# A change to a kernel

A Trainium2 kernel in raw Bass. Each change is traced through the code before it is run; then its result is given, and at the end why.

## The inputs

From the reference program:

~~~python
D_MODEL = 1024
BATCH = 1
SEQ = 512
DEPTH = 2
N_MIXERS = 2
D_FF = 2816
EPS = 1e-6
A_HEADS = 4
A_DK = 128
A_DV = 256
A_QK = A_HEADS * A_DK
A_V = A_HEADS * A_DV
A_CONV = 4
A_CHUNK = 64
A_PROJ = 2 * A_QK + 2 * A_V + 2 * A_HEADS
B_HEADS = 4
B_DH = 128
B_DV = 2 * B_DH
B_QK = B_HEADS * 2 * B_DH
B_V = B_HEADS * B_DV
B_PROJ = 2 * B_QK + B_V
ROPE_THETA = 500000.0
ROPE_DIM = B_DH // 4
Q_BLOCK = 128
N_A = (DEPTH + 1) // 2
N_B = DEPTH // 2
kernel_name = "hybrid_mlstm_diffattn_macaron_adaln"
_drawn_inputs = setup_inputs
def setup_inputs(seed: int = 0) -> dict:
    key = jax.random.key(seed)
    ks = jax.random.split(key, 24)
    f32 = jnp.float32
    def nrm(k, shape, scale):
        return jax.random.normal(k, shape, f32) * scale
    x = nrm(ks[0], (BATCH, SEQ, D_MODEL), 1.0)
    c = nrm(ks[1], (BATCH, D_MODEL), 1.0)
    offs = jax.random.randint(ks[2], (BATCH, 1), 0, 1024, dtype=jnp.int32)
    positions = (offs + jnp.arange(SEQ, dtype=jnp.int32)[None, :]).astype(jnp.int32)
    ada_w = nrm(ks[3], (DEPTH, D_MODEL, 9 * D_MODEL), 0.3 * D_MODEL ** -0.5)
    ada_base = jnp.zeros((DEPTH, 3, 3, D_MODEL), f32).at[:, :, 2, :].set(1.0)
    ada_b = (ada_base + nrm(ks[4], (DEPTH, 3, 3, D_MODEL), 0.02)).reshape(DEPTH, 9 * D_MODEL)
    norm_g = 1.0 + nrm(ks[5], (DEPTH, 3, D_MODEL), 0.02)
    ffn_w13 = nrm(ks[6], (DEPTH, 2, D_MODEL, 2 * D_FF), D_MODEL ** -0.5)
    ffn_w2 = nrm(ks[7], (DEPTH, 2, D_FF, D_MODEL), D_FF ** -0.5)
    a_w_in = nrm(ks[8], (N_A, D_MODEL, A_PROJ), D_MODEL ** -0.5)
    a_conv_w = nrm(ks[9], (N_A, A_CONV, 2 * A_QK), A_CONV ** -0.5)
    a_conv_b = nrm(ks[10], (N_A, 2 * A_QK), 0.02)
    i_bias = nrm(ks[11], (N_A, A_HEADS), 0.1)
    f_bias = jnp.linspace(3.0, 6.0, A_HEADS, dtype=f32)[None, :] + nrm(ks[12], (N_A, A_HEADS), 0.1)
    a_b_if = jnp.concatenate([i_bias, f_bias], axis=-1)
    a_norm_g = 1.0 + nrm(ks[13], (N_A, A_V), 0.02)
    a_w_out = nrm(ks[14], (N_A, A_V, D_MODEL), A_V ** -0.5)
    b_w_in = nrm(ks[15], (N_B, D_MODEL, B_PROJ), D_MODEL ** -0.5)
    b_lam = nrm(ks[16], (N_B, 4, B_DH), 0.1)
    b_norm_g = 1.0 + nrm(ks[17], (N_B, B_DV), 0.02)
    b_w_out = nrm(ks[18], (N_B, B_V, D_MODEL), B_V ** -0.5)
    final_g = 1.0 + nrm(ks[19], (D_MODEL,), 0.02)
    return {"x": x, "c": c, "positions": positions, "ada_w": ada_w, "ada_b": ada_b,
            "norm_g": norm_g, "ffn_w13": ffn_w13, "ffn_w2": ffn_w2,
            "a_w_in": a_w_in, "a_conv_w": a_conv_w, "a_conv_b": a_conv_b, "a_b_if": a_b_if,
            "a_norm_g": a_norm_g, "a_w_out": a_w_out,
            "b_w_in": b_w_in, "b_lam": b_lam, "b_norm_g": b_norm_g, "b_w_out": b_w_out,
            "final_g": final_g}
def setup_inputs(seed=0):
    import zlib
    import numpy as np
    out = dict(_drawn_inputs(seed))
    spreads = {}
    factors = {'a_conv_b': 8.0, 'a_norm_g': 12.773, 'b_norm_g': 23.937, 'final_g': 7.907}
    for name, (base, spread) in spreads.items():
        noise = np.random.default_rng([zlib.crc32(name.encode()), seed]).standard_normal(out[name].shape)
        drawn = base * np.exp(spread * noise) if base else spread * noise
        out[name] = __import__('jax').numpy.asarray(drawn.astype(out[name].dtype))
    for name, factor in factors.items():
        out[name] = (out[name] * factor).astype(out[name].dtype)
    return out
~~~

## The kernel

This version passes the check below. Parts that the changes do not touch are left out, as marked.

~~~python
import math
from contextlib import ExitStack
import numpy as np
import concourse.bass as bass
from concourse import mybir
F32 = mybir.dt.float32
F32R = mybir.dt.float32r
I32 = mybir.dt.int32
ALU = mybir.AluOpType
ACT = mybir.ActivationFunctionType
AX = mybir.AxisListType
P = 128
D = 1024
S = 512
FF = 2816
KT = D // P
FT = FF // P
ST = S // P
HEADS = 4
DK = 128
# ... lines 21 to 23 left out
LAYERS = 2
SUBS = 3 * LAYERS
# ... lines 26 to 31 left out
RAWS = 2
W2_SPLIT = (6, 6, 5, 5)
W2_START = (0, 6, 12, 17)
N13 = 2 * FT
NW2 = 4 * KT
UNITS_A = 8 + 1 + 8 + 8 + 8
UNITS_B = 16 + 8 + 8
# ... lines 39 to 44 stand in the diff
U_F0 = 0
U_A = U_F0 + UNITS[0]
U_F1 = U_A + UNITS_A
U_F2 = U_F1 + UNITS[1]
U_B = U_F2 + UNITS[2]
U_F3 = U_B + UNITS_B
U_FFN = (U_F0, U_F1, U_F2, U_F3)
# ... lines 52 to 76 left out
O_FFN = (O_F0, O_F1, O_F2, O_F3)
# ... lines 78 to 80 left out
SQ_BASE = tuple(sum(SQUARES[:r]) for r in range(SUBS))
ADD_BASE = tuple(SQ_BASE[r] + r for r in range(SUBS))
Q_F0 = 0
Q_A = Q_F0 + KT
# ... lines 85 to 87 left out
Q_B = Q_F2 + 2 * KT
Q_B_OUT = Q_B + 2 * KT
Q_F3 = Q_B_OUT + KT
Q_RESULT = Q_F3 + 2 * KT
Q_IN = (Q_F0, Q_A, Q_F1, Q_F2, Q_B, Q_F3, Q_RESULT)
HALVES = tuple(SQ_BASE[r] - KT * r for r in range(SUBS))
QK_TILE = tuple(8 * (r % 4 // 2) + 2 * (r // 4) + r % 2 for r in range(16))
H2 = S // 2
# ... lines 96 to 102 left out
COLS = {}
# ... lines 104 to 110 left out
def two_pi_parts(step):
    rest, parts = step * TWO_PI, []
    for _ in range(4):
        scale = 2.0 ** (10 - math.floor(math.log2(rest)))
        part = math.floor(rest * scale) / scale
# ... lines 116 to 118 left out
def build_trunk(nc, x_rows, x_cols, c_row, cols, gate_bias, rope_rows, positions, ada, w13, w2, wa, wb, out):
    ctx = ExitStack()
    with ctx:
        def sem(name):
            return ctx.enter_context(nc.semaphore(name))
# ... lines 124 to 137 left out
        mod = at("mod", [P, KT, S], F32, arena_home + 8192)
# ... lines 139 to 146 left out
        rstd = place("rstd", [P, S])
# ... lines 148 to 165 left out
        ones = place("ones", [P, P])
        ident = place("ident", [P, P])
# ... lines 168 to 170 left out
        std_col = place("std_col", [P, ST])
        inv_col = place("inv_col", [P, ST])
# ... lines 173 to 196 left out
        early_ada, x_tok, raw2, raw3 = carve(
            [("early_ada", [P, KT, EARLY, 1024]), ("x_tok", [P, ST, D]), ("raw2", [P, 1024]), ("raw3", [P, 1024])],
# ... lines 199 to 201 left out
        fifth_hi, fifth_lo = [at(f"fifth_{n}", [P, 1024], F32R, region + 65536 + 4096 * i)
                              for i, n in enumerate(("hi", "lo"))]
# ... lines 204 to 207 left out
        t_hi = [at(f"t_hi{i}", [P, KT // 2, H2], F32R, t_home[i][0]) for i in range(4)]
        t_lo = [at(f"t_lo{i}", [P, KT // 2, H2], F32R, t_home[i][1]) for i in range(4)]
        x_copy = nc.dram_tensor("x_copy", (P, KT, S), F32, kind="Internal").ap()
# ... lines 211 to 216 left out
        row_copy = nc.dram_tensor("row_copy", (2, HEADS, S), F32, kind="Internal").ap()
# ... lines 218 to 233 left out
        acc = ctx.enter_context(nc.psum_tensor("acc", [P, 4, S], F32))
        outp = ctx.enter_context(nc.psum_tensor("outp", [P, 2, S], F32))
        stats = ctx.enter_context(nc.psum_tensor("stats", [P, 2, S], F32))
        stat, aux = stats[:, 0, :], stats[:, 1, :]
        cond_bank = outp[:, :, :].rearrange("p a s -> p (a s)")
# ... lines 239 to 244 left out
        out_free = [sem(f"out_free{i}") for i in range(2)]
        sq_done = sem("sq_done")
        sq_added = sem("sq_added")
        stat_done = sem("stat_done")
        std_ready = sem("std_ready")
        rstd_ready = sem("rstd_ready")
        rstd_spread = sem("rstd_spread")
# ... lines 252 to 257 stand in the diff
        g_hi_ready = sem("g_hi_ready")
        g_lo_ready = sem("g_lo_ready")
        full_ready = sem("full_ready")
        whole_ready = sem("whole_ready")
        t_summed = sem("t_summed")
        gap_ready = sem("gap_ready")
        block_whole = sem("block_whole")
        soon_loaded = [sem(f"soon_loaded{i}") for i in range(2)]
# ... lines 266 to 348 left out
        stored = sem("stored")
# ... lines 350 to 354 left out
        def right_sum(t):
            rows, half = ((0, 0), (0, 1), (1, 1), (1, 0))[t]
            return mod[:, rows * KT // 2:(rows + 1) * KT // 2, tok(half)]
        def modulated_home(q, k):
            return mod[:, k % homes(q), :]
        def homes(q):
            return KT if any(Q_IN[n] <= q < Q_IN[n] + 2 * KT for n in N_FFN[1:]) else 4
# ... lines 362 to 371 left out
            p = [n for n in range(3) if LATE_SLICES[n][0] <= sl < LATE_SLICES[n][1]][0]
            return len(FAST_TILES) + sum(len(late_order(n)) for n in range(p)) + late_order(p).index((sl, k))
        def ada_buffer(a):
            return ada_early[a % 2][:, :] if a < len(FAST_TILES) else ada_raw[a % 4]
        def beside_pair(j):
            return [j - 1] if 1 <= j <= len(FAST_TILES) else []
        def tok(half):
# ... lines 379 to 384 stand in the diff
            return (outp, stats) if j % 2 == 0 else (acc[:, 0:2, :], acc[:, 2:4, :])
        def gate_halves(j):
            return fast_banks(j)[0][:, :, 0:H2]
        def up_halves(j):
            return fast_banks(j)[1][:, :, :].rearrange("p a (b s) -> p (a b) s", b=2)
        def fast_raw(j):
            return (1, 0) if j % 2 == 0 else (3, 2)
# ... lines 392 to 404 left out
        def _(sp):
            def load_unit(u, src, n=1024, after=None):
                base, more = u
                if 2 <= base < 4:
                    sp.dma_start(early_raw[base - 2][:, :], src).then_inc(early_raw_loaded[base - 2], 16)
                    return
                if base in (4, 5):
                    sp.wait_ge(lo_ready, base - 4 + 1)
                elif after is not None:
                    sp.wait_ge(lo_ready, after)
                elif base > 5:
                    sp.wait_ge(lo_ready, base + more - RAWS + 1)
                sp.dma_start(raw[base % RAWS][:, 0:n], src).then_inc(raw_loaded[base % RAWS], 16)
            def load_ada(sl, k):
                a = ada_place(sl, k)
                if a >= len(FAST_TILES):
                    sp.wait_ge(ada_used, a - 3)
                elif a >= 2:
                    sp.wait_ge(ada_used, a - 1)
                else:
                    sp.wait_ge(lo_ready, 4)
                sp.dma_start(ada_buffer(a), ada[sl * KT + k])\
# ... lines 427 to 432 left out
            def ffn_fast(p):
                B, W, n = U_FAST[p], W_FFN[p], N_FFN[p]
                def store_x(half):
                    if SOON[p] and half:
                        sp.wait_ge(sq_added, ADD_BASE[n - 1] + 1 + SQUARES[n - 1])
                    else:
                        sp.wait_ge(src_ready, Q_IN[n] + KT * (half + 1))
                    sp.dma_start(x_copy[:, :, tok(half)], x[:, :, tok(half)]).then_inc(x_stored, 16)
                def load_pair(j):
                    for part, buffer in enumerate(fast_raw(j)):
                        if j == SOON[p]:
                            sp.wait_ge(lo_ready, B - (B - 1 - buffer) % RAWS)
                        elif j == SOON[p] + 1:
                            sp.wait_ge(t_lo_ready, 4 * (p + 1))
                        else:
                            sp.wait_ge(lo_ready, B + FAST_SLOTS * (j - 2) + 3)
# ... lines 449 to 475 left out
                sp.wait_ge(unit_done, W)
                sp.dma_start(x[:, :, :], x_copy if p else x_cols).then_inc(x_loaded, 16)
                if p == 2:
                    sp.wait_ge(product_made, FAST_BEFORE[p] + FAST[p])
                    sp.dma_start(pos_i[:, :], positions.broadcast_to([ROPE_DIM, S])).then_inc(pos_loaded, 16)
                if p == 3:
                    with sp.Fori(0, KT - 1) as o:
# ... lines 483 to 490 left out
            def load_soon(p, q):
                sp.wait_ge(act_lo_ready, q + KT)
                for j in range(SOON[p]):
                    for part, first in enumerate((2, 0)):
                        sp.dma_start(soon[:, j, first:first + 2, :].rearrange("p a s -> p (a s)"),
                                     w13[p * N13 + 2 * (PLAIN[p] + j) + part]).then_inc(soon_loaded[j], 16)
            for j in range(ST):
                sp.dma_start(x_tok[:, j, :], x_rows[:, j, :]).then_inc(x_tok_loaded[j], 16)
            sp.dma_start(col[:, :], cols).then_inc(col_loaded, 16)
            for k in range(KT):
                if k < 4:
                    load13(0, k)
                sp.dma_start(early_ada[:, k, :, :], ada[k:k + KT + 1:KT].rearrange("u p n -> p u n"))\
# ... lines 504 to 506 left out
                load_unit((U_A + u, 0), wa[u])
            load_soon(1, Q_A_OUT)
            sp.wait_ge(av_done, HEADS)
            sp.dma_start(cond[:, :], c_row.broadcast_to([P, D])).then_inc(c_loaded, 16)
            ffn_fast(1)
            ffn_fast(2)
            with sp.Fori(0, UNITS_B // 4) as i:
                for k in range(4):
# ... lines 515 to 526 stand in the diff
            pool.memset(mask_st[:, :], 0.0).then_inc(pool_step, 1)
            pool.memset(mask_ts[:, :], 0.0).then_inc(pool_step, 1)
            pool.memset(ones[:, :], 1.0).then_inc(pool_consts, 1)
            pool.memset(eps[:, :], EPS).then_inc(pool_consts, 1)
            pool.wait_ge(pool_step, 3)
            pool.affine_select(out=ident[:, :], in_=ident[:, :], compare_op=ALU.not_equal, fill=1.0,
                               base=0, pattern=[[-1, P]], channel_multiplier=1).then_inc(pool_consts, 1)
            pool.affine_select(out=mask_st[:, :], in_=mask_st[:, :], compare_op=ALU.is_ge, fill=MASKED,
# ... lines 535 to 550 left out
            def spread_row(n, row, dst, ready, loaded):
# ... lines 552 to 554 left out
                pool.dma_start(dst[:, :, :], row_copy[n].unsqueeze(0).broadcast_to([P, HEADS, S])).then_inc(loaded, 16)
            spread_row(0, 4, neg_m, m_rows_ready, neg_m_loaded)
            spread_row(1, 6, exp_m, em_row_ready, exp_m_loaded)
            def whole(p, k):
                pool.wait_ge(act_lo_ready, Q_IN[N_FFN[p]] + 2 * KT)
                pool.tensor_tensor(mod[:, k, :], h_hi[:, k, :].bitcast(F32), h_lo[:, k, :].bitcast(F32), ALU.add)\
# ... lines 561 to 564 left out
        def _(pe):
# ... lines 566 to 581 left out
            def first_group(U, T, n):
# ... lines 583 to 588 left out
                for half in range(2):
                    together = 3 if half else 2
                    side_by_side = KT - 2 if half else KT
                    for k in range(side_by_side):
                        pe.wait_ge(act_lo_ready, Q_IN[n] + 8 * half + k + 1)
# ... lines 594 to 598 left out
                    for s in range(together):
                        for k in range(side_by_side, KT):
                            pe.wait_ge(act_lo_ready, Q_IN[n] + 8 * half + k + 1)
# ... lines 602 to 610 left out
            def out_product(U, T, q, s, k, early=()):
# ... lines 612 to 616 left out
                last = three(acc[:, s, :], *block_of((U + s) % SLOTS, k), *y, k == 0, k == KT - 1)
# ... lines 618 to 625 left out
            def v_half(U, T, first):
                for m in range(4):
# ... lines 628 to 630 left out
                    for tt in range(ST):
                        if m == 0:
                            take_acc(T, first + tt)
                        for k in (2 * m, 2 * m + 1):
                            last = v_product(acc[:, tt, :], tt, k, s)
# ... lines 636 to 638 left out
            def v_product(bank, tt, k, s):
                t, n = slice(tt * P, tt * P + P), k % 2 * 512
                return three(bank, h_hi[:, k, t], h_lo[:, k, t], w_hi[s][:, n:n + 512],
                             w_lo[s][:, n:n + 512], k == 0, k == KT - 1)
            def norm_sum(n, half):
                r = n - 1
                pe.wait_ge(sq_added, ADD_BASE[r] + 1 + (KT if half == 0 else SQUARES[r]))
                pe.matmul(mean_bank(half), ones[:, :], sumsq[:, tok(half)], start=True, stop=True)\
                  .then_inc(stat_done, 1)
            def seven_tiles_sum():
                pe.wait_ge(sq_added, ADD_BASE[SUBS - 1] + KT)
# ... lines 650 to 663 stand in the diff
                        pe.wait_ge(lo_ready, s + 1)
                        pe.wait_ge(x_kept_act, 2 + s // 2)
                    pe.wait_ge(act_lo_ready, k + 1)
                    last = three(acc[:, s, :], *block_of(s, k), h_hi[:, k, :], h_lo[:, k, :], k == 0, k == KT - 1)
                    if k == KT - 1:
                        last.then_inc(unit_done, 1)
                def add_zeros(s, n, alone=False):
                    for i in range(n):
                        pe.matmul(acc[:, s, :], zero[:, 0:P], zero[:, :], start=alone and i == 0,
# ... lines 673 to 693 left out
                for s in range(2):
                    for w in block_of(s, k):
                        pe.matmul(acc[:, s, :], w, h_hi[:, k, :], start=False, stop=False)
                pe.wait_ge(act_lo_ready, k + 1)
                for s in range(2):
                    pe.matmul(acc[:, s, :], block_of(s, k)[0], h_lo[:, k, :], start=False, stop=True)\
# ... lines 700 to 702 left out
            def seven_products(p, j, more=0):
# ... lines 704 to 708 left out
                def term(bank, n, part, hi, lo, start):
                    s = (B + n) % SLOTS
                    for k in range(KT // 2):
                        c = slice(part * 512 + k * P, part * 512 + k * P + P)
# ... lines 713 to 732 left out
                term(gate[:, 1, 0:H2], 0, 0, *block_of_h(0, 0), True).then_inc(tap_ready, 1)
                term(up[:, 1, 0:H2], 0, 1, *factor(T3, 2), True).then_inc(unit_done, 1)
                lows(1)
                pe.wait_ge(tap_done, first + 1)
                term(gate[:, 1, 0:H2], 1, 1, *factor(T2, 3), False).then_inc(tap_ready, 1)
                term(gate[:, 0, 0:H2], 1, 0, *block_of_h(1, 0), False).then_inc(unit_done, 1)
                lows(2)
                pe.wait_ge(tap_done, first + 2)
                term(gate[:, 1, 0:H2], 2, 1, *factor(T1, 1), False).then_inc(tap_ready, 1)
                term(up[:, 0, 0:H2], 2, 0, *factor(T4, 4), False).then_inc(unit_done, 1)
                lows(3)
                pe.wait_ge(tap_done, first + 3)
                term(gate[:, 1, 0:H2], 3, 0, *block_of_h(1, 1), False).then_inc(unit_done, 1)
            def ffn(p):
# ... lines 747 to 760 left out
                def out_tile(j, bank, t, use, more=0, hold=False, between=lambda m: None):
                    pe.wait_ge(out_free[bank], O_FFN[p][bank] + 1 + use + more)
# ... lines 763 to 790 left out
            def out_projection(U, T, O, n, early=()):
                for half in range(2):
                    t = tok(half)
                    for s in range(4, 8):
                        if half and s < 6:
                            pe.wait_ge(out_free[s - 4], O[s - 4] + 1)
# ... lines 797 to 807 left out
            def mixer_a():
# ... lines 809 to 839 left out
                def mix(h, between=()):
# ... lines 841 to 846 left out
                    pe.wait_ge(out_free[0], O_A[0] + h + 1)
                    pe.wait_ge(out_free[1], O_A[1] + h + 1)
# ... lines 849 to 912 left out
            def mixer_b():
# ... lines 914 to 939 left out
                def turn(n):
                    h, i = divmod(n, ST)
                    pe.wait_ge(p_ready, n + 1)
                    pe.wait_ge(out_free[n % 2], O_B[n % 2] + n // 2 + 1)
# ... lines 944 to 947 left out
                def mix(h):
                    for j in range(2):
                        pe.wait_ge(out_free[j], O_B[j] + 1 + 2 * h + 2)
# ... lines 951 to 1020 left out
            pe.wait_ge(rstd_ready, 2)
            pe.matmul(aux[:, :], ones[:, :], rstd[:, :], start=True, stop=True).then_inc(rstd_spread, 2)
            pe.wait_ge(lam_mul_ready, 1)
            pe.matmul(stat[:, 0:2], ones[:, :], lam_mul[:, :], start=True, stop=True).then_inc(lam_sum_done, 1)
# ... lines 1025 to 1035 left out
        def _(act):
            def high_part(base, more=0, n=1024):
# ... lines 1038 to 1049 left out
                act.activation(dst[:, 0:n], src[:, 0:n], ACT.Copy).then_inc(hi_ready, 1)
            def split_high(q, k, t=slice(0, S), bias=None, dst=None):
                act.wait_ge(src_ready, q + 1)
                if bias is None:
                    ins = act.activation(h_hi[:, k, t] if dst is None else dst, buf[k % 2][:, t], ACT.Copy)
                else:
                    ins = act.activation(h_hi[:, k, t], modulated_home(q, k)[:, t], ACT.Identity,
                                         bias=bias[:, k:k + 1])
                ins.then_inc(act_hi_ready, 1)
            def root(n, half):
                act.wait_ge(stat_done, 2 * (n - 1) + half + 1)
                act.activation(rstd[:, tok(half)], mean_bank(half), ACT.Sqrt, bias=eps[:, 0:1], scale=1.0 / D)\
                   .then_inc(std_ready, 1)
            def norm(n, U, last_square, mixer=False):
# ... lines 1064 to 1077 left out
                if mixer:
                    for k in range(KT // 2, KT):
                        act.wait_ge(act_lo_ready, Q_IN[n] + k + 1)
# ... lines 1081 to 1088 left out
            def gate_of(p, f):
# ... lines 1090 to 1093 left out
                act.activation(buf[j][:, :], acc[:, 2 * j, :], ACT.Silu).then_inc(acc_free[2 * j], 1)
            def product_high(p, f):
                j = f % 2
                act.wait_ge(acc_free[2 * j + 1], T_FFN[p][2 * j + 1] + f // 2 + 1)
                act.activation(g_hi[:, f, :], buf[j][:, :], ACT.Copy).then_inc(g_hi_ready, 1)
            def fast_pairs(p):
                B, W, F, c = U_FAST[p], W_FFN[p], FAST_BEFORE[p], PLAIN[p] - 4
                def full_modulated(ks):
                    for k in ks:
                        act.wait_ge(act_lo_ready, Q_IN[N_FFN[p]] + KT + k + 1)
# ... lines 1104 to 1112 left out
                def factor_high(j, n):
# ... lines 1114 to 1118 left out
                    act.activation(slot(w_hi[(B + n) % SLOTS], n), two_factors(p, j, n), ACT.Copy).then_inc(hi_ready, 1)
                def tap(j, n):
# ... lines 1121 to 1123 left out
                    act.activation(dst, gate[:, 1, 0:H2], ACT.Copy).then_inc(tap_done, 1)
                def keep_shared(j):
# ... lines 1126 to 1128 left out
                    act.activation(shared[j % 2][:, :], fast_banks(j)[1][:, 1, 0:H2], ACT.Copy).then_inc(shared_kept, 1)
# ... lines 1130 to 1134 left out
                def fast_high(j):
                    act.wait_ge(product_made, F + j + 1)
                    act.activation(g_hi[:, PLAIN[p] + j, :], buf[j % 2][:, :], ACT.Copy).then_inc(g_hi_ready, 1)
# ... lines 1138 to 1205 left out
            def ffn(p):
# ... lines 1207 to 1219 left out
                def out_tile(o, more=0):
                    for m in range(4):
                        high_part(W + 4 * (o + 1) + m, 8 * more, W2_SPLIT[m] * P)
                    act.wait_ge(out_free[o % 2], O_FFN[p][o % 2] + 1 + o // 2 + 1 + more)
# ... lines 1224 to 1226 left out
                def last_tile(half):
                    bank = 1 - half
                    act.wait_ge(out_free[bank], O_FFN[p][bank] + 1 + KT // 2 + half)
# ... lines 1230 to 1236 left out
            def out_projection(U, T, O, r):
# ... lines 1238 to 1241 left out
                def last_tile(o, half):
                    if half and o < 6:
                        act.wait_ge(out_free[o - 4], O[o - 4] + 2)
# ... lines 1245 to 1250 left out
            def mixer_a():
# ... lines 1252 to 1263 left out
                def o_gate(t):
                    act.wait_ge(unit_done, U + 17 + t + 1)
                    act.activation(a_o[:, t, :], stat[:, :], ACT.Tanh, scale=0.5).then_inc(a_o_ready, 1)
                def decays(h):
# ... lines 1268 to 1270 left out
                    for j in range(ST):
                        u = u_col[:, 4 * j + h:4 * j + h + 1]
                        o = WT_OFF[j]
                        ins = act.activation(a_wt[h % 2][:, o:o + P], buf[h % 2][:, j * P:(j + 1) * P],
                                             ACT.Exp, bias=u)
                        if j < ST - 1:
                            ins = act.activation(a_wt[h % 2][:, o + P:o + S - j * P],
                                                 neg_m[:, h, (j + 1) * P:S], ACT.Exp, bias=u)
                    ins.then_inc(decay_ready, 1)
                def head_square(h):
                    for d in range(2):
                        act.wait_ge(out_free[d], O_A[d] + 1 + h + 1)
# ... lines 1283 to 1289 left out
                def keep_factor(h, bank):
                    act.wait_ge(a_inv_spread, h + 1)
                    act.activation(exp_m[:, h, :], bank, ACT.Copy).then_inc(a_factor_ready, 1)
                v_evac(U + 9, a_v, 0, 0)
                act.wait_ge(m_rows_ready, 1)
                act.activation(rows[:, 6, :], rows[:, 5, :], ACT.Exp, scale=-1.0).then_inc(em_row_ready, 1)
# ... lines 1296 to 1344 left out
            def mixer_b():
                U, T = U_B, T_B
                def keep_qk(t, bank):
                    act.activation(b_qk[:, QK_TILE[t], :], acc[:, bank, :], ACT.Copy,
                                   scale=DK ** -0.5 if QK_TILE[t] < 8 else 1.0).then_inc(acc_free[bank], 1)
# ... lines 1350 to 1379 left out
                def keep_turned(n):
# ... lines 1381 to 1384 left out
                    act.activation(b_at[h % 2][:, 0:i + 1, i * P:(i + 1) * P],
                                   outp[:, n % 2, 0:(i + 1) * P].rearrange("p (j k) -> p j k", k=P), ACT.Copy)\
                       .then_inc(out_free[n % 2], 1)
# ... lines 1388 to 1400 left out
                def keep_factor(h):
                    act.wait_ge(b_inv_spread, h - 1)
                    act.activation(b_qk[:, 9 + 2 * h, :], aux[:, :], ACT.Copy).then_inc(b_factor_ready, 1)
# ... lines 1404 to 1443 left out
            act.activation(cond[:, :], cond_bank, ACT.Copy).then_inc(cond_ready, 1)
# ... lines 1445 to 1449 left out
            act.activation(std_col[:, :], tok_sum[:, :], ACT.Sqrt, bias=eps[:, 0:1], scale=1.0 / D)\
               .then_inc(std_ready, 2)
            def keep_x(k):
                act.wait_ge(x_turned, k + 2)
                act.activation(x[:, k:k + 2, :], acc[:, k % 4:k % 4 + 2, :], ACT.Copy).then_inc(x_kept_act, 1)
            def pool_shift(k):
                n = POOL_SHIFTS.index(k) + 1
                act.wait_ge(shift_product, n)
                act.activation(early_ada[:, k, 0, :], early_ada[:, k, 0, :], ACT.Copy,
# ... lines 1459 to 1464 left out
            def first_split(k):
                act.wait_ge(src_ready, k + 1)
# ... lines 1467 to 1469 left out
            def first_whole(k):
                act.wait_ge(act_lo_ready, k + 1)
                act.activation(mod[:, k, :], stat[:, :], ACT.Identity, bias=ada_v[:, 0, k:k + 1])\
# ... lines 1473 to 1500 left out
            root(SUBS, 0)
            def final_scale(k):
                act.activation(x[:, k, tok(1)], x[:, k, tok(1)], ACT.Copy,
                               scale=col[:, COLS["final_g"] + k:COLS["final_g"] + k + 1]).then_inc(final_scaled, 1)
            for k in range(KT - 1):
                final_scale(k)
            last_square()
            final_scale(KT - 1)
# ... lines 1509 to 1514 stand in the diff
            def link(ins):
                chain[0] += 1
                ins.then_inc(dve_step, 1)
                dve.wait_ge(dve_step, chain[0])
            def colv(name, k, n=1):
                return col[:, COLS[name] + k:COLS[name] + k + n]
            def low_part(base, more=0, n=1024):
# ... lines 1522 to 1525 left out
            def lows(q, bias, make, t=slice(0, S)):
                def low(k):
                    dve.wait_ge(act_hi_ready, q + k + 1)
                    hi = h_hi[:, k, t].bitcast(F32)
                    if bias is None:
                        ins = dve.tensor_tensor(h_lo[:, k, t], buf[k % 2][:, t], hi, ALU.subtract)
                    else:
                        ins = dve.scalar_tensor_tensor(out=h_lo[:, k, t], in0=modulated_home(q, k)[:, t],
                                                       scalar=bias[:, k:k + 1], in1=hi,
                                                       op0=ALU.add, op1=ALU.subtract)
                    ins.then_inc(act_lo_ready, 1)
# ... lines 1537 to 1543 left out
            def inverse_rms(n, half):
                dve.wait_ge(std_ready, 2 * n + half + 1)
                dve.reciprocal(rstd[:, tok(half)], rstd[:, tok(half)]).then_inc(rstd_ready, 1)
            def soon_sums(p, j, n):
                done = 3 * (FAST_BEFORE[p] + j)
                if n == 0:
                    dve.wait_ge(soon_loaded[j], 32 * uses_soon(p))
                    dve.tensor_tensor(soon[:, j, 4:6, :], soon[:, j, 1:3, :],
                                      soon[:, j, 0:1, :].broadcast_to([P, 2, 512]), ALU.add).then_inc(sums_ready, 1)
# ... lines 1553 to 1556 left out
            def norm(n, U, update=None, add=None, mixer=False):
# ... lines 1558 to 1582 left out
                def modulated(k, half):
                    if k == 0:
                        dve.wait_ge(rstd_ready, 2 * n + half + 1)
# ... lines 1586 to 1589 left out
                    if mixer and half and k == KT // 2 + 1:
                        dve.wait_ge(src_ready, Q_IN[n] + KT + KT // 2)
                        dve.tensor_tensor(right_sum(T1), right_sum(T1), right_sum(T3), ALU.subtract)\
                           .then_inc(t_summed, 1)
                    dve.scalar_tensor_tensor(out=modulated_home(Q_IN[n], k)[:, tok(half)], in0=x[:, k, tok(half)],
                                             scalar=scale_col[:, k:k + 1], in1=rstd[:, tok(half)],
                                             op0=ALU.mult, op1=ALU.mult).then_inc(src_ready, 1)
# ... lines 1597 to 1671 left out
            def fast_pairs(p):
# ... lines 1673 to 1684 left out
                def right_sums_soon():
                    shift = ada_v[:, 3 * N_FFN[p], :]
                    dve.wait_ge(act_lo_ready, Q_IN[N_FFN[p]] + 2 * KT)
                    dve.wait_ge(t_summed, 4 * p + 1)
                    dve.wait_ge(gap_ready, uses_soon(p))
                    for k in range(KT // 2):
                        ins = dve.scalar_tensor_tensor(out=mod[:, k, tok(1)], in0=mod[:, KT // 2 + k, tok(1)],
                                                       scalar=shift_gap[:, k:k + 1], in1=mod[:, k, tok(1)],
                                                       op0=ALU.add, op1=ALU.subtract)
                    ins.then_inc(t_summed, 1)
                    dve.wait_ge(t_summed, 4 * p + 2)
                    for k in range(KT // 2):
                        row = KT // 2 + k
                        ins = dve.scalar_tensor_tensor(out=mod[:, row, tok(1)], in0=mod[:, row, tok(1)],
                                                       scalar=shift[:, row:row + 1], in1=mod[:, k, tok(0)],
                                                       op0=ALU.add, op1=ALU.add)
                    ins.then_inc(t_summed, 1)
# ... lines 1702 to 1705 left out
                def right_low(i):
# ... lines 1707 to 1709 left out
                    if t == T2:
                        ins = dve.scalar_tensor_tensor(out=t_lo[t][:, :, :], in0=right_sum(t), scalar=-1.0, in1=hi,
                                                       op0=ALU.mult, op1=ALU.subtract)
                    else:
                        ins = dve.tensor_tensor(t_lo[t][:, :, :], right_sum(t), hi, ALU.subtract)
                    ins.then_inc(t_lo_ready, 1)
# ... lines 1716 to 1908 left out
            def mixer_a():
# ... lines 1910 to 1916 left out
                for t in range(8):
# ... lines 1918 to 1923 left out
                    for back in range(1, TAPS):
                        ins = dve.scalar_tensor_tensor(out=y[:, back:S], in0=p[:, 0:S - back],
# ... lines 1926 to 1929 left out
                    ins.then_inc(acc_free[t % 4], 1)
# ... lines 1931 to 1938 left out
                dve.tensor_copy(R[1], aux[32:32 + HEADS, :]).then_inc(dve_step, 1)
                dve.tensor_copy(R[2], aux[96:96 + HEADS, :]).then_inc(dve_step, 1)
                dve.tensor_copy(R[0], aux[64:64 + HEADS, :]).then_inc(dve_step, 1)
# ... lines 1942 to 1973 left out
                def weights(h):
# ... lines 1975 to 1981 left out
                    for j in range(1, ST):
# ... lines 1983 to 1987 left out
                        ins = dve.tensor_tensor(a_ws[h % 2][:, n:], w,
# ... lines 1989 to 1991 left out
                    ins.then_inc(weights_summed, 1)
                def divisor(h):
# ... lines 1994 to 1999 left out
                    dve.tensor_tensor(rstd[:, :], aux[:, :], rstd[:, :], ALU.max).then_inc(den_read, 1)
                    dve.wait_ge(den_read, h + 1)
                    link(dve.reciprocal(sq[:, :], rstd[:, :]))
                def heads_out(h):
                    dve.wait_ge(av_done, h + 1)
                    for d in range(2):
                        dve.tensor_tensor(a_h[:, 2 * h + d, :], outp[:, d, :], sq[:, :], ALU.mult)\
                           .then_inc(out_free[d], 1)
# ... lines 2008 to 2056 left out
                def make(t):
# ... lines 2058 to 2062 left out
                    dve.scalar_tensor_tensor(out=buf[t % 2][:, :], in0=a_o[:, t, :],
                                             scalar=ag_col[:, t:t + 1], in1=exp_m[:, h, :],
                                             op0=ALU.mult, op1=ALU.mult).then_inc(src_ready, 1)
# ... lines 2066 to 2116 left out
            def mixer_b():
# ... lines 2118 to 2164 left out
                def inverse(h):
                    cs = slice(ST * h, ST * h + ST)
                    dve.wait_ge(b_std_ready, h + 1)
                    if h < 2:
                        dve.reciprocal(b_qk[:, 9 + 2 * h, :], b_qk[:, 9 + 2 * h, :]).then_inc(b_factor_ready, 1)
# ... lines 2170 to 2175 left out
                def make(t):
# ... lines 2177 to 2180 left out
                    dve.scalar_tensor_tensor(out=buf[t % 2][:, :], in0=b_o[:, t, :],
                                             scalar=bg_col[:, t % 2:t % 2 + 1], in1=b_qk[:, 9 + 2 * h, :],
                                             op0=ALU.mult, op1=ALU.mult).then_inc(src_ready, 1)
# ... lines 2184 to 2247 left out
            for k in range(2):
                dve.wait_ge(x_turned, k + 1)
                dve.tensor_copy(x[:, k, :], acc[:, k, :]).then_inc(x_kept_dve, 1)
            dve.wait_ge(pool_consts, 5)
            dve.wait_ge(std_ready, 2)
            link(dve.reciprocal(inv_col[:, :], std_col[:, :]))
            dve.tensor_tensor(rstd[:, :].rearrange("p (j k) -> p j k", k=P),
                              ident[:, :].unsqueeze(1).broadcast_to([P, ST, P]),
                              inv_col[:, :].unsqueeze(2).broadcast_to([P, ST, P]), ALU.mult)\
               .then_inc(rstd_ready, 2)
# ... lines 2258 to 2265 left out
            def first_scale(k):
                dve.wait_ge(early_loaded[k], 16)
                ada_tile(early_ada[:, k, 1, :], cond_bank, scale_col[:, k:k + 1], scale_summed,
                         scale=colv("norm_g", k), onto=gate_col[:, k:k + 1])
# ... lines 2270 to 2273 left out
            def first_modulated(k):
                dve.wait_ge(scale_summed, k + 1)
                if k == 0:
                    dve.wait_ge(rstd_spread, 2)
# ... lines 2278 to 2285 left out
                dve.scalar_tensor_tensor(out=stat[:, :], in0=x[:, k, :], scalar=scale_col[:, k:k + 1],
                                         in1=aux[:, :], op0=ALU.mult, op1=ALU.mult).then_inc(src_ready, 1)
# ... lines 2288 to 2294 left out
            def last_whole(k, n):
                dve.wait_ge(act_lo_ready, k + n)
                dve.tensor_tensor(mod[:, k:k + n, :], h_hi[:, k:k + n, :].bitcast(F32),
# ... lines 2298 to 2309 left out
            for j in range(2):
                dve.memset(outp[:, j, 0:1], 0.0).then_inc(out_free[j], 1)
# ... lines 2312 to 2318 left out
            norm(5, U_F3, *mixer_b(), mixer=True)
            update, add = ffn(3)
            inverse_rms(SUBS, 0)
            dve.wait_ge(rstd_ready, 2 * SUBS + 1)
            for k in range(KT):
                dve.scalar_tensor_tensor(out=x[:, k, tok(0)], in0=x[:, k, tok(0)],
                                         scalar=colv("final_g", k), in1=rstd[:, tok(0)],
# ... lines 2326 to 2342 stand in the diff
def v_units(w):
    return w.reshape(4, 2, P, 2, 512).transpose(3, 0, 2, 1, 4).reshape(8, P, 1024)
def columns(v):
    return v.reshape(-1, P).T
def kernel(**inputs):
    import concourse.bacc as bacc
    from concourse.bass_utils import run_bass_kernel_spmd
    a = {k: np.asarray(v) for k, v in inputs.items()}
    gates = np.zeros((D, P), np.float32)
# ... lines 2352 to 2356 left out
    cols = np.concatenate([
        columns(a["ada_b"]), columns(a["norm_g"]), columns(a["final_g"]),
        a["a_conv_w"][0].reshape(TAPS, 8, P).transpose(2, 1, 0).reshape(P, 32),
        columns(a["a_conv_b"][0]), columns(a["a_norm_g"][0]), columns(a["b_norm_g"][0]),
        a["b_lam"][0].T], axis=1)
    inv_freq = (ROPE_THETA ** (-np.arange(0, ROPE_DIM, 2, dtype=np.float64) / ROPE_DIM)).astype(np.float32)
    rope_rows = np.stack([np.concatenate([inv_freq, inv_freq]),
                          np.repeat(np.array([-1.0, 1.0], np.float32), HALF)], axis=1)
    arrays = {
        "x_rows": a["x"][0].reshape(ST, P, D).transpose(1, 0, 2),
        "x_cols": a["x"][0].T.reshape(KT, P, S).transpose(1, 0, 2),
        "c_row": a["c"],
        "cols": cols,
        "gate_bias": a["a_b_if"][0].reshape(2, HEADS).T,
        "rope_rows": rope_rows,
        "positions": a["positions"],
        "ada": a["ada_w"].reshape(LAYERS, D, 9, KT, P).transpose(0, 2, 3, 4, 1).reshape(SLICES * KT, P, D),
        "w13": a["ffn_w13"].reshape(4, KT, P, 2, FT, P).transpose(0, 4, 3, 2, 1, 5).reshape(4 * N13, P, D),
        "w2": a["ffn_w2"].reshape(4, FT, P, KT, P).transpose(0, 3, 2, 1, 4).reshape(4 * KT, P, FF),
        "wa": np.concatenate([tiles(w_in[:, 0:1024]), tiles(gates), v_units(w_in[:, 1024:2048]),
                              tiles(w_in[:, 2048:3072]), tiles(a["a_w_out"][0])]),
        "wb": np.concatenate([qk[0:4], v[0:4], qk[4:16], v[4:8], tiles(a["b_w_out"][0])]),
    }
    nc = bacc.Bacc("TRN2", target_bir_lowering=False, num_devices=1, dynamic_dma_scratch_size=1024)
# ... lines 2381 to 2387 stand in the diff
~~~

## The check

Each version is built for the chip and then run in the instruction-level simulator with its race detector on. The run must end, and the outputs must be finite and agree with the reference within bounds. A version can fail by a data race, a semaphore race, a deadlock, NaN or inf, wrong values, a read of memory that it has not written, or a refusal by the build. The simulator fills memory that was never written with NaN and refuses most reads of bytes that still belong to an earlier tile.

## Change 1, to the kernel above

~~~diff
--- before.py
+++ after.py
@@ -39,6 +39,7 @@
 PLAIN = (4, 2, 4, 2)
 FAST = tuple(FT - n for n in PLAIN)
 FAST_SLOTS = 4
+ROW_PARTS = (slice(0, 3 * P), slice(3 * P, 6 * P), slice(6 * P, 8 * P))
 SOON = tuple(4 - n for n in PLAIN)
 PAIR_LOADS = tuple((n - m) // 2 for n, m in zip(FAST, SOON))
 UNITS = tuple(2 * n + FAST_SLOTS * m + NW2 for n, m in zip(PLAIN, FAST))
@@ -252,6 +253,9 @@
         scale_ready = sem("scale_ready")
         gate_ready = sem("gate_ready")
         final_scaled = sem("final_scaled")
+        inv_ready = sem("inv_ready")
+        out_turned = sem("out_turned")
+        row_scaled = [sem(f"row_scaled{j}") for j in range(2)]
         src_ready = sem("src_ready")
         act_hi_ready = sem("act_hi_ready")
         act_lo_ready = sem("act_lo_ready")
@@ -379,6 +383,9 @@
             return slice(half * H2, (half + 1) * H2)
         def head_bank(h, d):
             return outp[:, d, :] if h == HEADS - 1 else (stat, aux)[d][:, :]
+        def row_bank(j, part):
+            return (aux, outp[:, 1, :])[j] if part == 2 else acc[:, 2 * part + j, :]
+        out_rows = mod[:, 0:4, :].rearrange("p (j a) s -> p j (a s)", j=2)
         def mean_bank(half):
             return aux[:, 0:H2] if half == 0 else stat[:, H2:S]
         def fast_banks(j):
@@ -515,12 +522,17 @@
                     load_unit((U_B + k, 4 * i), wb[4 * i + k])
             load_soon(3, Q_B_OUT)
             ffn_fast(3)
-            for half in range(2):
-                for k, n in ((0, 4), (4, 2), (6, 2)):
-                    sp.wait_ge(src_ready, Q_IN[SUBS] + 8 * half + k + n)
-                    sp.dma_start(out[k:k + n, :, tok(half)].rearrange("k p s -> p k s"),
-                                 x[:, k:k + n, tok(half)]).then_inc(stored, 16)
-            sp.wait_ge(stored, 16 * 6)
+            by_feature = out[0].rearrange("(k p s) -> k p s", k=KT, p=P)
+            by_token = out[1].rearrange("(j p d) -> j p d", j=2, p=P)
+            for k, n in ((0, 4), (4, 2), (6, 2)):
+                sp.wait_ge(src_ready, Q_IN[SUBS] + k + n)
+                sp.dma_start(by_feature[k:k + n].rearrange("k p s -> p k s"),
+                             x[:, k:k + n, tok(0)]).then_inc(stored, 16)
+            for i, d in enumerate(ROW_PARTS):
+                for j in range(2):
+                    sp.wait_ge(row_scaled[j], i + 1)
+                    sp.dma_start(by_token[j, :, d], out_rows[:, j, d]).then_inc(stored, 16)
+            sp.wait_ge(stored, 16 * (3 + 2 * len(ROW_PARTS)))
         @block.gpsimd
         def _(pool):
             pool.memset(ident[:, :], 0.0).then_inc(pool_step, 1)
@@ -650,14 +662,25 @@
                 for j in range(2):
                     pe.matmul(stat[:, H2 + j:H2 + j + 1], sumsq[:, H2 + j * P:H2 + j * P + P], ones[:, 0:1],
                               start=j == 0, stop=False, skip_group_check=True)
+            def turn_out(k):
+                pe.wait_ge(final_scaled, k + 1)
+                part = k // 3
+                if k == 6:
+                    pe.wait_ge(std_ready, 2 * SUBS + 1)
+                    pe.wait_ge(out_free[1], O_FFN[3][1] + 1 + KT // 2)
+                for j in range(2):
+                    pe.transpose(row_bank(j, part)[:, k % 3 * P:k % 3 * P + P], x[:, k, H2 + j * P:H2 + j * P + P], ident[:, :])\
+                      .then_inc(out_turned, 1)
             def final_norm_sum():
+                for k in range(2):
+                    turn_out(k)
                 pe.wait_ge(sq_done, SQ_BASE[SUBS - 1] + SQUARES[SUBS - 1])
                 for j in range(2):
                     last = pe.matmul(stat[:, H2 + j:H2 + j + 1], sq[:, H2 + j * P:H2 + j * P + P], ones[:, 0:1],
                                      start=False, stop=True, skip_group_check=True)
                 last.then_inc(stat_done, 1)
-                pe.wait_ge(rstd_ready, 2 * SUBS + 2)
-                pe.matmul(aux[:, 0:H2], ones[:, :], rstd[:, tok(1)], start=True, stop=True).then_inc(rstd_spread, 1)
+                for k in range(2, KT):
+                    turn_out(k)
             def opening_group():
                 def product(s, k):
                     if k == 0:
@@ -1509,6 +1532,11 @@
             act.wait_ge(stat_done, 2 * SUBS)
             act.activation(std_col[:, 0:2], stat[:, H2:H2 + 2], ACT.Sqrt, bias=eps[:, 0:1], scale=1.0 / D)\
                .then_inc(std_ready, 1)
+            act.wait_ge(inv_ready, 1)
+            for part, d in enumerate(ROW_PARTS):
+                act.wait_ge(out_turned, d.stop // P * 2)
+                act.activation(out_rows[:, 1, d], row_bank(1, part)[:, 0:d.stop - d.start], ACT.Copy, scale=inv_col[:, 1:2])\
+                   .then_inc(row_scaled[1], 1)
         @block.vector
         def _(dve):
             chain = [0]
@@ -2326,17 +2354,12 @@
                                          op0=ALU.mult, op1=ALU.mult).then_inc(src_ready, 1)
             update()
             dve.wait_ge(std_ready, 2 * SUBS + 2)
-            link(dve.reciprocal(inv_col[:, 0:2], std_col[:, 0:2]))
-            for j in range(2):
-                ins = dve.tensor_scalar(rstd[:, H2 + j * P:H2 + j * P + P], ident[:, :], inv_col[:, j:j + 1], None,
-                                        ALU.mult)
-            ins.then_inc(rstd_ready, 1)
-            dve.wait_ge(rstd_spread, 3)
-            dve.wait_ge(final_scaled, KT)
-            for k, n in ((0, 4), (4, 2), (6, 2)):
-                dve.tensor_tensor(x[:, k:k + n, tok(1)], x[:, k:k + n, tok(1)],
-                                  aux[:, 0:H2].unsqueeze(1).broadcast_to([P, n, H2]), ALU.mult)\
-                   .then_inc(src_ready, n)
+            dve.reciprocal(inv_col[:, 0:2], std_col[:, 0:2]).then_inc(inv_ready, 1)
+            dve.wait_ge(inv_ready, 1)
+            for part, d in enumerate(ROW_PARTS):
+                dve.wait_ge(out_turned, d.stop // P * 2 - 1)
+                dve.tensor_scalar(out_rows[:, 0, d], row_bank(0, part)[:, 0:d.stop - d.start], inv_col[:, 0:1], None, ALU.mult)\
+                   .then_inc(row_scaled[0], 1)
 def tiles(w):
     n = w.shape[1] // P
     return w.reshape(KT, P, n, P).transpose(2, 1, 0, 3).reshape(n, P, KT * P)
@@ -2381,7 +2404,8 @@
     arrays = {k: np.ascontiguousarray(v) for k, v in arrays.items()}
     aps = [nc.dram_tensor(k, v.shape, mybir.dt.from_np(v.dtype), kind="ExternalInput").ap()
            for k, v in arrays.items()]
-    out = nc.dram_tensor("out", (KT, P, S), F32, kind="ExternalOutput").ap()
+    out = nc.dram_tensor("out", (2, D * H2), F32, kind="ExternalOutput").ap()
     build_trunk(nc, *aps, out)
     r = run_bass_kernel_spmd(nc, [arrays], core_ids=[0])
-    return r.results[0]["out"].reshape(D, S).T.reshape(1, S, D)
+    halves = r.results[0]["out"].reshape(2, D * H2)
+    return np.concatenate([halves[0].reshape(D, H2).T, halves[1].reshape(H2, D)]).reshape(1, S, D)
~~~

### Trace

1. Hunks in order.
- `ROW_PARTS`: feature slices 0:384, 384:768, 768:1024.
- Four new semaphores: `inv_ready`, `out_turned`, `row_scaled0`, `row_scaled1`.
- `row_bank(j, part)` names `acc` banks 0 to 3, then `aux` or `outp[:, 1]`. `out_rows` is a view of `mod[:, 0:4, :]` as [P, 2, 1024].
- Sync queue: 3 stores of half 0, 6 stores of half 1, `stored` awaited at 16*9.
- TensorE: `turn_out` added; `final_norm_sum` loses the matmul spreading `rstd` and its `rstd_ready` wait.
- ScalarE: three scaled copies for j = 1 after the square root.
- VectorE: the `rstd` diagonal and three multiplies are removed; the reciprocal now increments `inv_ready`, and three scaled copies for j = 0 are added.
- Host: `out` becomes (2, D*H2) and the return value is assembled from two halves.

2. Are the numbers right? `x[:, k, H2 + j * P : ...]` is 128 features by 128 tokens. Its transpose puts tokens H2 + 128j + p on partitions and features 128k.. on columns `k % 3 * P`. For k = 0 the columns are 0:128 of part 0; k = 5 gives part 1, columns 256:384; k = 7 gives part 2, columns 128:256. These match `row_bank(...)[:, 0:d.stop - d.start]` with widths 384, 384, 256. The sum matmul has `sq[:, H2 + j*P ...]` stationary and a column of `ones` moving, so `stat[:, H2 + j]` holds the sum for token 128j + p on partition p, and `inv_col[:, j]` is the matching per-partition factor. The gain `final_g` is applied to `x` by `final_scale` before the transpose. The mathematics is unchanged.

3. Does the gain spoil the squares? `final_scale(k)` rewrites `x[:, k, tok(1)]`, and the last tile's call comes after `last_square()` on the same engine. That order is not altered by the diff, and the transposes only read.

4. Output layout. `by_feature` is (8, 128, 256) over row 0; the host reads it as (1024, 256) and transposes to 256 tokens by 1024. `by_token` is (2, 128, 1024) over row 1; the host reads (256, 1024). Concatenated, they give 512 by 1024. `out_rows[:, j, d]` is [128, width] and `by_token[j, :, d]` has the same shape. `D * H2` = 262144 = 8*128*256 = 2*128*1024. Every output element is written once.

5. Counting `out_turned`. Each k adds 2, j = 0 first. VectorE waits for `d.stop // P * 2 - 1` = 5, 11, 15: the j = 0 transposes of k = 2, 5, 7. ScalarE waits for 6, 12, 16: the j = 1 ones. The TensorE page says matmuls complete in program order, so 5 implies that all earlier j = 0 transposes have landed. The values fit.

6. Can a reader meet TensorE in the same bank? After 5, VectorE reads `acc` bank 0; TensorE goes on with bank 1, then 2 and 3, then `aux` and `outp[:, 1]`. After 6, ScalarE reads bank 1. After 15, VectorE reads `aux` while the last transpose writes `outp[:, 1]`. No bank is written again after its reader is released. The PSUM page makes a collision a matter of bank and quadrant, and these banks differ throughout.

7. Are the destination banks free?
- `aux`: its last content is `mean_bank(0)`, read by `root(SUBS, 0)`, which makes the 13th `std_ready` increment: 2 at the opening, 10 for norms 1 to 5, then 1. `turn_out(6)` waits for `2 * SUBS + 1` = 13. Closed.
- `outp[:, 1]`: tiles 1, 3, 5 use bank 1, and tile 7 half 0 does too, since `bank = 1 - half`. ScalarE's `last_tile(0)` waits for `O_FFN[p][bank] + 1 + KT // 2`, the exact value that `turn_out(6)` awaits. Tile 7 half 1 uses bank 0. Closed.
- `acc` 0 to 3: their last use is the final gate and up pairs. Those reads produce `buf`, then `g_hi` and its low part, which the second FFN product consumes before `final_norm_sum`. The lines of that product's waits are left out, but the data dependency runs through `product_made` and `g_hi_ready`.

8. The pending sum. `seven_tiles_sum` opens accumulation in the `stat` bank, and `turn_out(0)` and `turn_out(1)` come before it resumes. Would a transpose clear its written bits? The PSUM page confines a clear to the bank written. These two write `acc` banks 0 and 1, and later ones never touch `stat`. Several transposes in one bank accumulate nothing, so a clear there loses no data.

9. Deadlock. ScalarE runs `final_scale(0)` to `(6)`, `last_square`, `final_scale(7)`, then waits for `stat_done` 12. TensorE needs `final_scaled` 1 and 2 first, both ahead of `last_square`; then `sq_done`, then the sum giving `stat_done` 12; then k = 2 to 7, needing at most 8, already reachable. VectorE's `update()` comes before its `std_ready` 14 wait and needs nothing from the transposes; its reciprocal then releases ScalarE's `inv_ready`. There is no cycle. The sync queue waits on `row_scaled[j]` 1, 2, 3, and each engine increments its own semaphore three times. Nine stores make 144, the value awaited.

10. Removed lines. `rstd_spread` 3 loses its producer and its waiter together; so does `rstd_ready` 14. The final eight `src_ready` increments go with the half 1 store waits. VectorE's `final_scaled` wait is replaced by TensorE's, and `x` half 1 is no longer written by VectorE there.

11. Is `mod` still in use when `out_rows` is written? The writes follow `inv_ready`, hence the final sum, hence the last FFN product's evacuation. The last readers of `mod` make the shared sums and factors for products consumed before that. The other arena tenants are not all printed, but no remaining reader uses anything except `x`, `ident`, PSUM, `inv_col` and, in the stores, the new `out_rows`. VectorE writes rows 0 and 1, ScalarE rows 2 and 3: disjoint.

12. Operands. The transposes take fp32 SBUF data, fp32 `ident` and fp32 PSUM. The scaled copies read one PSUM tensor each and a [P, 1] fp32 scalar. VectorE waits on `inv_ready` between the reciprocal and its first use as a scalar, which the VectorE page requires. ScalarE waits on the same semaphore. The total of semaphores is not printed; with four more it cannot be summed here.

13. Weighing: no fault was met. The riskiest new access is the transpose into `aux` and `outp[:, 1]`, closed by `pe.wait_ge(std_ready, 2 * SUBS + 1)` and `pe.wait_ge(out_free[1], O_FFN[3][1] + 1 + KT // 2)`. What remains open is the unseen arena and `acc` ordering, which the data chain covers. The forecast is that this version will pass.

Verdict before the run: it passes the check (chance of passing: 87 in 100).

### Result

The version passed the check.

## Why change 1 passed

A near version failed with a data race:

~~~text
PsumBankConflict: PSUM bank conflict (core 0): DVE READ(acc) and the earlier PE WRITE(acc) both use PSUM bank 1, partitions 0-31, and nothing orders them: the earlier instruction is PE instruction #11862 and engine DVE is only synchronized with PE instructions through #11856.
Prior Instruction I-8227 :  PE Matmult wait:S[final_scaled]>=8 out=[dt.float32@acc_set+896:[[2048, 128], [1, 128]]] in=[dt.float32@ident_85_set:[[128, 128], [1, 128]], dt.float32@x_49_set+3840:[[4096, 128], [1, 128]]] start_tensor_calc=True stop_tensor_calc=True is_transpose=True tile_size=(128, 128) tile_position=(0, 0)  update:S[out_turned]++1
[cut]
~~~

From that version to this one:

~~~diff
--- before.py
+++ after.py
@@ -40,5 +40,5 @@
 FAST = tuple(FT - n for n in PLAIN)
 FAST_SLOTS = 4
-ROW_PARTS = (slice(0, 5 * P), slice(5 * P, 8 * P))
+ROW_PARTS = (slice(0, 3 * P), slice(3 * P, 6 * P), slice(6 * P, 8 * P))
 SOON = tuple(4 - n for n in PLAIN)
 PAIR_LOADS = tuple((n - m) // 2 for n, m in zip(FAST, SOON))
@@ -384,5 +384,6 @@
         def head_bank(h, d):
             return outp[:, d, :] if h == HEADS - 1 else (stat, aux)[d][:, :]
-        turned_rows = acc.rearrange("p (j a) s -> p j (a s)", j=2)
+        def row_bank(j, part):
+            return (aux, outp[:, 1, :])[j] if part == 2 else acc[:, 2 * part + j, :]
         out_rows = mod[:, 0:4, :].rearrange("p (j a) s -> p j (a s)", j=2)
         def mean_bank(half):
@@ -664,6 +665,10 @@
             def turn_out(k):
                 pe.wait_ge(final_scaled, k + 1)
+                part = k // 3
+                if k == 6:
+                    pe.wait_ge(std_ready, 2 * SUBS + 1)
+                    pe.wait_ge(out_free[1], O_FFN[3][1] + 1 + KT // 2)
                 for j in range(2):
-                    pe.transpose(turned_rows[:, j, k * P:(k + 1) * P], x[:, k, H2 + j * P:H2 + j * P + P], ident[:, :])\
+                    pe.transpose(row_bank(j, part)[:, k % 3 * P:k % 3 * P + P], x[:, k, H2 + j * P:H2 + j * P + P], ident[:, :])\
                       .then_inc(out_turned, 1)
             def final_norm_sum():
@@ -1529,7 +1534,7 @@
                .then_inc(std_ready, 1)
             act.wait_ge(inv_ready, 1)
-            for d in ROW_PARTS:
+            for part, d in enumerate(ROW_PARTS):
                 act.wait_ge(out_turned, d.stop // P * 2)
-                act.activation(out_rows[:, 1, d], turned_rows[:, 1, d], ACT.Copy, scale=inv_col[:, 1:2])\
+                act.activation(out_rows[:, 1, d], row_bank(1, part)[:, 0:d.stop - d.start], ACT.Copy, scale=inv_col[:, 1:2])\
                    .then_inc(row_scaled[1], 1)
         @block.vector
@@ -2352,7 +2357,7 @@
             dve.reciprocal(inv_col[:, 0:2], std_col[:, 0:2]).then_inc(inv_ready, 1)
             dve.wait_ge(inv_ready, 1)
-            for d in ROW_PARTS:
+            for part, d in enumerate(ROW_PARTS):
                 dve.wait_ge(out_turned, d.stop // P * 2 - 1)
-                dve.tensor_scalar(out_rows[:, 0, d], turned_rows[:, 0, d], inv_col[:, 0:1], None, ALU.mult)\
+                dve.tensor_scalar(out_rows[:, 0, d], row_bank(0, part)[:, 0:d.stop - d.start], inv_col[:, 0:1], None, ALU.mult)\
                    .then_inc(row_scaled[0], 1)
 def tiles(w):
~~~

The easiest place to break was a reader draining one part while TensorE is still turning later features. The PSUM page gives the rule: two engines must not access the same bank and quadrant at once, whichever columns they touch. Here `row_bank` gives every part and `j` its own bank. The waits of 5, 11, 15 (VectorE) and 6, 12, 16 (ScalarE) therefore come after the last write to the bank being read.

The near version cut at `5 * P` over `turned_rows`, where bank 1 holds k = 4 to 7 for j = 0. VectorE's first part waits for 5*2-1 = 9, the j = 0 transpose of k = 4, then reads 128 columns of bank 1 while k = 5 to 7 still write there. The message's writer fits: `acc_set+896` is column 384 of bank 1, and `x_49_set+3840` is 7*512 + 256, so k = 7, j = 0, out_turned 15. That is six transposes after the ninth, as #11862 is six after #11856. The reader is likely the first part's `tensor_scalar`.

Part 2 has no free `acc` bank left, so `turn_out(6)` also waits on `std_ready` 13 and `out_free[1]` before using `aux` and `outp[:, 1]`.

On a chip. No chip run of this version is shown, and a pass in the simulator leaves that open.

The trace in hindsight. The forecast was right. Step 6 decided it: it walked each reader's bank against the transposes still to come, with the waits counted in step 5. Step 7 closed the reuse of `aux` and `outp[:, 1]` by the two added waits. The recount gives the same values: 5, 11, 15 and 6, 12, 16 for `out_turned`, 13 for `std_ready`, 144 for `stored`. Step 7 on `acc`, step 9 on `update()` and step 11 on the arena rested partly on left-out lines. The pass settles, for the simulator, those orderings and the semaphore count left open in step 12.

To carry over. When a PSUM evacuation is split into parts that overlap later TensorE writes, check that no later write that is not ordered after the part's read enters a bank and quadrant the part reads; disjoint columns are not enough.
